# A change to a kernel

A Trainium2 kernel in Tile. Each change is traced through the code before it is run; then its result is given, and at the end why.

## The inputs

From the reference program:

~~~python
D_MODEL = 1024
BATCH = 1
SEQ = 256
DEPTH = 2
MIX_WIDTH = D_MODEL
POOL_WIDTH = MIX_WIDTH // 2
POOL_WINDOWS = (2, 4, 8, 16)
N_POOL_GROUPS = len(POOL_WINDOWS)
POOL_GROUP = POOL_WIDTH // N_POOL_GROUPS
ATTN_WIDTH = MIX_WIDTH - POOL_WIDTH
HEAD_DIM = 64
N_HEADS = ATTN_WIDTH // HEAD_DIM
N_KV_HEADS = 2
GQA_GROUP = N_HEADS // N_KV_HEADS
WINDOW = 128
BLOCK = 128
Q_OFF = POOL_WIDTH
K_OFF = Q_OFF + N_HEADS * HEAD_DIM
V_OFF = K_OFF + N_KV_HEADS * HEAD_DIM
IN_WIDTH = V_OFF + N_KV_HEADS * HEAD_DIM
N_KEYS = 128
N_EXPERTS = N_KEYS * N_KEYS
PEER_HEADS = 8
PEER_TOPK = 16
D_KEY = 256
D_HALF = D_KEY // 2
PEER_CHUNK = 128
RMS_EPS = 1e-6
N_MOD = 6
FOX_HEADS = 8
FOX_HEAD_DIM = 64
FOX_WIDTH = FOX_HEADS * FOX_HEAD_DIM
MLA_HEADS = 8
MLA_NOPE_DIM = 64
MLA_ROPE_DIM = 32
MLA_V_DIM = 64
MLA_WIDTH = MLA_HEADS * MLA_V_DIM
D_MIX = FOX_WIDTH + MLA_WIDTH
Q_LORA_RANK = 256
KV_LORA_RANK = 128
ROPE_THETA = 10000.0
Q_BLOCK = 128
N_GROUPS = 8
EXPERTS_PER_GROUP = 4
def setup_inputs(seed=0):
    out = dict(first_inputs(seed))
    for name, value in second_inputs(seed + 1).items():
        if name != "x":
            out[name + "_2"] = value
    return out
def setup_inputs(seed=0):
    import zlib
    import numpy as np
    out = dict(_drawn_inputs(seed))
    spreads = {}
    factors = {'q_norm_g': 3.276,
     'k_norm_g': 3.165,
     'q_norm_2': 5.29,
     'fox_out_norm_2': 2.86,
     'ffn_norm_2': 2.965,
     'final_norm_2': 2.823}
    for name, (base, spread) in spreads.items():
        noise = np.random.default_rng([zlib.crc32(name.encode()), seed]).standard_normal(out[name].shape)
        drawn = base * np.exp(spread * noise) if base else spread * noise
        out[name] = __import__('jax').numpy.asarray(drawn.astype(out[name].dtype))
    for name, factor in factors.items():
        out[name] = (out[name] * factor).astype(out[name].dtype)
    return out
~~~

## The kernel

This version passes the check below. Parts that the changes do not touch are left out, as marked.

~~~python
import math
from contextlib import ExitStack
import numpy as np
import concourse.bacc as bacc
import concourse.bass as bass
import concourse.tile as tile
from concourse import mybir
from concourse.bass_utils import run_bass_kernel_spmd
F32 = mybir.dt.float32
F32R = mybir.dt.float32r
BF16 = mybir.dt.bfloat16
F16 = mybir.dt.float16
# ... lines 13 to 16 left out
AX = mybir.AxisListType
PSUM = bass.MemoryType.PSUM
P = 128
T = 256
D = 1024
NCH = D // P
L = 2
NEG = -1.0e30
CUT, GCUT = 512, 896
# ... lines 26 to 31 left out
C_ID, C_IOTA, C_TRI, C_STRI, C_ONE = 0, 128, 256, 384, 512
C_MASK, C_IO16, C_IO32, C_SUM = 640, 768, 784, 816
C_EPS, C_N = 856, 864
# ... lines 35 to 79 left out
    heads = np.arange(D)
# ... lines 81 to 111 left out
G_N1, G_N2, G_MIX, G_A2, G_F2, G_O2, G_QL, G_KVL, G_Q, G_K, G_PS, G_NUM = 0, 8, 16, 24, 32, 40, 48, 50, 51, 52, 53, 57
class Kern:
    def __init__(self, tc, a, out, ctx):
        self.tc, self.nc, self.a, self.out = tc, tc.nc, a, out
        nc = self.nc
        self.cp = ctx.enter_context(tc.tile_pool(name="cp", bufs=1))
        self.ps = ctx.enter_context(tc.tile_pool(name="ps", bufs=8, space=PSUM))
        self.x = self.cp.tile([P, 2, D], F32, name="x")
        self.cst = self.cp.tile([P, C_N], F32, name="cst")
        self.gn = self.cp.tile([P, L, G_NUM], F32, name="gn")
        self.A = self.cp.tile([P, AREG], F32, name="A")
        self.hh = self.cp.tile([P, NCH, T], F32R, name="hh")
        self.hl = self.cp.tile([P, NCH, T], F32R, name="hl")
# ... lines 125 to 135 left out
        self.id = self.cst[:, C_ID:C_ID + P]
        self.ones = self.cst[:, C_ONE:C_ONE + 32]
        self.eps = self.cst[:, C_EPS:C_EPS + 1]
    def n(self, s):
        self.uid += 1
        return f"{s}{self.uid}"
    def bank(self, shape=(P, 512)):
        t = self.ps.tile([P, 512], F32, tag="bank", name=self.n("bank"))
        return t
    def ar(self, off, *shape):
        size = int(np.prod(shape))
        t = self.A[:, off:off + size]
        if len(shape) == 1:
            return t
        names = "abcd"[:len(shape)]
        return t.rearrange("p (" + " ".join(names) + ") -> p " + " ".join(names),
                           **{k: v for k, v in zip(names[1:], shape[1:])})
    def split(self, hi, lo, src, scale=None, eng=None, mid=None):
        if scale is None:
            self.nc.scalar.activation(hi, src, AF.Copy)
            if mid:
                mid()
            (eng or self.nc.vector).tensor_tensor(lo, src, hi.bitcast(F32), op=ALU.subtract)
        else:
            self.nc.scalar.activation(hi, src, AF.Copy, scale=scale)
            self.nc.vector.scalar_tensor_tensor(lo, src, scale, hi.bitcast(F32), op0=ALU.mult, op1=ALU.subtract)
    def mm3(self, ps, lh, ll, rh, rl, start, stop):
        mm = self.nc.tensor.matmul
        mm(ps, lh, rh, start=start, stop=False, skip_group_check=True)
        mm(ps, lh, rl, start=False, stop=False, skip_group_check=True)
        mm(ps, ll, rh, start=False, stop=stop, skip_group_check=True)
# ... lines 167 to 171 left out
    def rstd(self, pool, ss, n, width):
        nc = self.nc
        t = pool.tile([P, 2, n], F32, name=self.n("nw"), tag=f"nw{n}", bufs=2)
        a, y = t[:, 0, :], t[:, 1, :]
        nc.scalar.activation(y, ss, AF.Ln, bias=self.eps, scale=1.0 / width)
        nc.scalar.activation(y, y, AF.Exp, scale=-0.5)
        nc.vector.tensor_scalar(ss, ss, 1.0 / width, EPS, op0=ALU.mult, op1=ALU.add)
        nc.vector.scalar_tensor_tensor(a, y, -0.5, y, op0=ALU.mult, op1=ALU.mult)
        nc.vector.tensor_tensor(a, a, ss, op=ALU.mult)
        nc.vector.scalar_tensor_tensor(ss, a, 1.5, y, op0=ALU.add, op1=ALU.mult)
# ... lines 182 to 190 left out
    def make_h(self, pool, tmp, scale, bias=None, hf=None, first=None, mods=None):
        nc = self.nc
        banks = [self.bank() for _ in range(NCH // 2)]
        with self.tc.manual_schedule(engines={nc.vector.engine, nc.scalar.engine}):
            for tb in range(2):
                r = self.norm_stats(pool, tb, tmp[:, 0:512], tmp[:, 768 + 4 * tb:771 + 4 * tb])
                diag = tmp[:, 512 + tb * P:512 + (tb + 1) * P]
                nc.vector.tensor_scalar(diag, self.id, r, None, op0=ALU.mult)
                for ch in range(NCH):
                    q = ch % 2 * 256 + tb * P
                    nc.tensor.matmul(banks[ch // 2][:, q:q + P], self.x[:, tb, ch * P:(ch + 1) * P], diag, start=True,
                                     stop=True, skip_group_check=True)
            def evac(chs):
                for ch in chs:
                    src = hf[:, ch, :] if mods and ch in self.HALVES[1] else banks[ch // 2][:, ch % 2 * 256:ch % 2 * 256 + 256]
                    if bias is None:
                        self.split(self.hh[:, ch, :], self.hl[:, ch, :], src, scale[:, ch:ch + 1])
                    elif ch in (1, 3, 5):
                        nc.scalar.activation(hf[:, ch, :], src, AF.Identity, scale=scale[:, ch:ch + 1],
                                             bias=bias[:, ch:ch + 1])
                    else:
                        nc.vector.tensor_scalar(hf[:, ch, :], src, scale[:, ch:ch + 1], bias[:, ch:ch + 1],
                                                op0=ALU.mult, op1=ALU.add)
                    if bias is not None and ch % 2:
                        s = slice(ch - 1, ch + 1)
                        nc.scalar.activation(self.hh[:, s, :], hf[:, s, :], AF.Copy)
                        (nc.gpsimd if ch in ((3, 5) if mods else (1, 5)) else nc.vector).tensor_tensor(
                            self.hl[:, s, :], hf[:, s, :], self.hh[:, s, :].bitcast(F32), op=ALU.subtract)
            if mods:
                for c2 in (1, 3):
                    nc.scalar.copy(hf[:, 2 * c2:2 * c2 + 2, :], banks[c2].rearrange("p (c t) -> p c t", c=2))
                mods(evac)
                return None
            pre = first()
            evac(range(NCH))
        return pre
    def transposed_y(self, y, tb, half):
        nc = self.nc
        b = self.bank()
        for i in range(4):
            nc.tensor.transpose(b[:, i * P:(i + 1) * P], y[:, tb, (4 * half + i) * P:(4 * half + i + 1) * P], self.id)
        s, ts = slice(4 * half, 4 * half + 4), slice(tb * P, (tb + 1) * P)
        self.split(self.hh[:, s, ts], self.hl[:, s, ts], b.rearrange("p (c t) -> p c t", c=4))
    def split_tile(self, pool, src, width, gain=None, eng=None, mid=None):
        wh = pool.tile([P, width], F32R, name=self.n("wh"), tag="wh", bufs=2)
# ... lines 236 to 242 stand in the diff
            self.mm3(banks[tb][i], self.hh[:, ch, ts], self.hl[:, ch, ts], wh[:, n0:n1], wl[:, n0:n1],
# ... lines 244 to 250 stand in the diff
                    mid()
                for tb in range(2):
                    for i in range(len(groups)):
                        for h in held:
                            product(tb, i, *h)
                        if tb == i == 0 and after and ch in after:
                            after[ch]()
                held = []
    def softmax(self, pool, b, score, prob):
        nc = self.nc
        nh = 8
        nb = b + 1
        nk, hpb = nb * P, 4 // nb
        stat = pool.tile([P, 3, 8], F32, name=self.n("stat"), tag="stat", bufs=4)
        m, negm, sums = (stat[:, i, :] for i in range(3))
        banks = []
        for i in range(nh // hpb):
            bk = self.bank()
            for k in range(hpb):
                score(i * hpb + k, nk, bk[:, k * nk:(k + 1) * nk])
            score(None, nk, (i, hpb, bk))
            nc.vector.tensor_reduce(m[:, i * hpb:(i + 1) * hpb], bk.rearrange("p (h k) -> p h k", h=hpb),
                                    axis=AX.X, op=ALU.max)
            banks.append(bk)
        nc.vector.tensor_scalar(negm, m, -1.0, None, op0=ALU.mult)
        yield
        for h in range(nh):
            nc.scalar.activation(prob[:, h, :nk], banks[h // hpb][:, (h % hpb) * nk:(h % hpb + 1) * nk], AF.Exp,
                                 bias=negm[:, h:h + 1], accum_out=sums[:, h:h + 1])
        nc.vector.reciprocal(sums, sums)
        return sums
    def transposed_probs(self, prob, pt, nb):
        nc = self.nc
        for q in range(8 * nb // 4):
            bk = self.bank()
            for i in range(4):
                h, kb = divmod(q * 4 + i, nb)
                nc.tensor.transpose(bk[:, i * P:(i + 1) * P], prob[:, h, kb * P:(kb + 1) * P], self.id)
            eng = nc.scalar.copy if q % 2 else nc.vector.tensor_copy
            eng(pt[:, q * 4:q * 4 + 4, :], bk.rearrange("p (c t) -> p c t", c=4))
    def attend(self, pool, b, score, vfn, prob, pt, out, sq):
        nc, nh, nb = self.nc, 8, b + 1
        sums = yield from self.softmax(pool, b, score, prob)
        yield
        self.transposed_probs(prob, pt, nb)
        ms = pool.tile([P, 8], F32, name=self.n("ams"), tag="ams", bufs=4)
        po = self.bank()
# ... lines 298 to 302 left out
        heads = lambda t: t.rearrange("p (h d) -> p h d", h=8)
        nc.scalar.activation(sq, po, AF.Square)
        nc.vector.tensor_reduce(ms, heads(sq), axis=AX.X, op=ALU.add)
        nc.vector.tensor_tensor(ms, ms, sums, op=ALU.mult)
        nc.vector.tensor_tensor(ms, ms, sums, op=ALU.mult)
        self.rstd(pool, ms, 8, 64)
        nc.vector.tensor_tensor(sums, sums, ms, op=ALU.mult)
        nc.vector.tensor_tensor(heads(out), heads(po), sums.unsqueeze(2).to_broadcast([P, 8, 64]), op=ALU.mult)
# ... lines 311 to 318 left out
        self.m1, self.m2, self.m3, self.bias = (self.M[:, 512 * i:512 * i + 512] for i in range(4))
# ... lines 320 to 323 left out
        g, ch = divmod(c, NCH)
# ... lines 325 to 329 left out
    def ada_bias(self, l, g, m, eng=None):
# ... lines 331 to 341 left out
        nc, ch = self.nc, c % NCH
# ... lines 343 to 349 left out
        g, ch = divmod(c, NCH)
# ... lines 351 to 367 left out
        tb = self.bank()[:, 0:128 * k]
# ... lines 369 to 385 left out
        g, ch = divmod(c, NCH)
# ... lines 387 to 392 left out
    HALVES = (0, 1, 4, 5), (2, 3, 6, 7)
# ... lines 394 to 411 left out
        tb = self.bank()[:, 0:256]
# ... lines 413 to 422 left out
    def gate_rows(self, m, j0, r, scale=1.0):
# ... lines 424 to 431 left out
    def residual(self, banks, grow=None, tmp=None, f=None):
        nc = self.nc
        for tb in range(2):
            for h in range(2):
                hs = slice(h * 512, (h + 1) * 512)
                if grow is None:
                    nc.vector.tensor_tensor(self.x[:, tb, hs], banks[tb][h], self.x[:, tb, hs], op=ALU.add)
                    continue
                t = tmp[:, h, :]
                if f is None:
                    nc.vector.tensor_tensor(t, banks[tb][h], grow[:, hs], op=ALU.mult)
                else:
                    nc.vector.scalar_tensor_tensor(t, banks[tb][h], f[tb], grow[:, hs], op0=ALU.mult, op1=ALU.mult)
                nc.vector.tensor_tensor(self.x[:, tb, hs], t, self.x[:, tb, hs], op=ALU.add)
    def m1_loads(self, l):
        nc, a, ar = self.nc, self.a, self.ar
        w_in, w_out = ar(8192, NCH, 1280), ar(18432, NCH, D)
# ... lines 449 to 460 left out
    def mixer1(self, l, loads=(), mods=None):
        nc, a, ar = self.nc, self.a, self.ar
        w_in = ar(8192, NCH, 1280)
# ... lines 464 to 470 left out
        bias = ar(1024, 8, T)
# ... lines 472 to 474 left out
        qT = ar(5632, 4, T)
        kT = ar(6656, T)
        p_sb = ar(6912, 2, 512)
        prob = [ar(0, 8, P), ar(8192, 8, T)]
        ptr = [ar(10240, 8, P), ar(12288, 16, P)]
# ... lines 480 to 482 left out
        gn = self.gn[:, l, :]
        act, vec, pl, pe = nc.scalar, nc.vector, nc.gpsimd, nc.tensor
        with self.tc.tile_pool(name=self.n("m1"), bufs=1, reuse_waits="tile") as pool, ExitStack() as man:
# ... lines 486 to 563 left out
                ms = pool.tile([P, 10], F32, name=self.n("ms"), tag="ms", bufs=2)
# ... lines 565 to 592 left out
            def scores(b, heads):
                nk, hpb = (b + 1) * P, 4 // (b + 1)
                for h in heads:
                    kv, j = divmod(h, 4)
                    ks = slice(kv * 64, kv * 64 + 64)
                    pe.matmul(b_s[b][h // hpb][:, h % hpb * nk:(h % hpb + 1) * nk], qT[ks, j, b * P:(b + 1) * P], kT[ks, 0:nk],
                              start=True, stop=True, skip_group_check=True)
            def maxima(b, i):
                nk, hpb = (b + 1) * P, 4 // (b + 1)
                bk, hs = b_s[b][i].rearrange("p (h k) -> p h k", h=hpb), slice(i * hpb, (i + 1) * hpb)
                vec.tensor_tensor(bk, bk, bias[:, hs, 256 - nk:256], op=ALU.add)
                vec.tensor_reduce(m[:, b, hs], bk, axis=AX.X, op=ALU.max)
                vec.scalar_tensor_tensor(negm[:, b, hs], m[:, b, hs], -1.0, nsink[:, hs], op0=ALU.mult, op1=ALU.min)
                vec.tensor_tensor(es[:, b, hs], sink[:, hs], negm[:, b, hs], op=ALU.add)
            def exps(b, heads):
                nk, hpb = (b + 1) * P, 4 // (b + 1)
                for h in heads:
                    act.activation(prob[b][:, h, :], b_s[b][h // hpb][:, h % hpb * nk:(h % hpb + 1) * nk], AF.Exp,
                                   bias=negm[:, b, h:h + 1], accum_out=sums[:, b, h:h + 1])
                hs = slice(heads[0], heads[-1] + 1)
                act.activation(es[:, b, hs], es[:, b, hs], AF.Exp)
# ... lines 614 to 628 left out
            def times_v(b):
                nb, po = b + 1, self.bank()
                pv = ptr[b].rearrange("p (k j b) t -> p k b j t", k=2, b=nb)
                for kb in range(nb):
                    for kv in range(2):
                        ks = slice(64 * kv, 64 * kv + 64)
                        pe.matmul(po[ks, :], v_sb[:, kb, ks], pv[:, kv, kb], start=kb == 0, stop=kb == nb - 1,
                                  skip_group_check=True, tile_position=(0, 64 * kv))
                return po
# ... lines 638 to 669 left out
            def out_proj(chs, pre, mid=None):
                bs = [[self.bank() for _ in range(2)] for _ in range(2)]
                self.token_proj(pool, lambda ch: w_out[:, ch, :], chs, (chs[0], chs[-1]), [(0, 512), (512, 1024)], bs, pre=pre, mid=mid,
                                gain=gn[:, G_MIX:G_MIX + 8])
                return bs
# ... lines 675 to 759 left out
    def peer(self, l, hook=None):
        nc, a, ar = self.nc, self.a, self.ar
# ... lines 762 to 771 left out
        m1, free = self.m1, self.M[:, 1024:2048]
# ... lines 773 to 775 left out
        with self.tc.tile_pool(name=self.n("pe"), bufs=1, reuse_waits="tile") as pool:
# ... lines 777 to 781 left out
                wh = pool.tile([P, D], F32R, name=self.n("wh"), tag="wh", bufs=2)
                wl = pool.tile([P, D], F32R, name=self.n("wl"), tag="wl", bufs=2)
# ... lines 784 to 901 left out
            def scores(j):
                nonlocal sbanks
                if j % 4 == 0:
                    sbanks = [self.bank(), self.bank()]
                for tb in range(2):
                    nc.tensor.matmul(sbanks[tb][:, (j % 4) * P:(j % 4 + 1) * P], q[:, tb * P:(tb + 1) * P],
                                     sk[:, j % 2, :], start=True, stop=True, skip_group_check=True)
# ... lines 909 to 982 left out
            for i1 in range(P):
# ... lines 984 to 989 left out
                if i1 != P - 2:
                    for tb in range(2):
                        ts = slice(tb * P, (tb + 1) * P)
                        for h in range(2):
                            hs = slice(h * 512, (h + 1) * 512)
                            for i, ac, wh, wl in held:
                                self.mm3(banks[tb][h], ac[:, 0, ts], ac[:, 1, ts], wh[:, hs], wl[:, hs], i == 0, i == P - 1)
                    held = []
                if hook:
                    hook(i1)
            self.residual(banks, grow, ar(off + D, 2, 512))
    def rope_tables(self):
        nc, a = self.nc, self.a
        self.rcos = self.cp.tile([P, 2, 32], F32, name="rcos")
        self.rsin = self.cp.tile([P, 2, 32], F32, name="rsin")
        with self.tc.tile_pool(name="rope", bufs=1, reuse_waits="tile") as pool:
# ... lines 1006 to 1017 left out
            nc.vector.tensor_scalar(k, k, big, None, op0=ALU.subtract)
            rest = 2 * math.pi
            for i in range(8):
                e = 2.0 ** (math.floor(math.log2(abs(rest))) - 5)
                part = math.floor(rest / e) * e
                rest -= part
                nc.vector.scalar_tensor_tensor(ang, k, -part, ang, op0=ALU.mult, op1=ALU.add)
            top = 3.1415925
            nc.vector.tensor_scalar(ang, ang, top, -top, op0=ALU.min, op1=ALU.max)
            nc.scalar.activation(self.rsin[:, :, 16:32], ang, AF.Sin)
            nc.vector.tensor_scalar(self.rsin[:, :, 0:16], self.rsin[:, :, 16:32], -1.0, None, op0=ALU.mult)
            nc.vector.scalar_tensor_tensor(ang, ang, -1.0, ang, op0=ALU.mult, op1=ALU.max)
# ... lines 1030 to 1038 stand in the diff
        nc.vector.tensor_tensor(v, v, cos, op=ALU.mult)
        nc.vector.tensor_tensor(v, v, t, op=ALU.add)
    def m2_loads(self, l):
        nc, a, ar = self.nc, self.a, self.ar
        w_r, wqk, w_o = ar(0, NCH, 936), ar(7488, 8, D), ar(18432, NCH, D)
        def rows(dst, src, ch):
            return lambda: nc.sync.dma_start(dst[:, ch:ch + 2, :],
                                             src[l, ch * P:(ch + 2) * P, :].rearrange("(c p) n -> p c n", p=P))
        def qk(j):
            return lambda: nc.sync.dma_start(wqk[:, j:j + 2, :],
                                             a["w2qk"][l, j:j + 2].rearrange("j p c n -> p j (c n)"))
        def lat():
            nc.sync.dma_start(ar(15680, 2, 768), a["w_uq"][l].rearrange("(c p) n -> p c n", p=P))
            nc.sync.dma_start(ar(17216, D), a["w_ukv"][l].rearrange("p s h d -> p (s h d)"))
        return ([(30 + 4 * ch, rows(w_r, a["w2r"], ch)) for ch in range(0, NCH, 2)] +
                [(62 + 4 * j, qk(j)) for j in range(0, 8, 2)] + [(92, lat)] +
                [(96 + 4 * ch, rows(w_o, a["w_o"], ch)) for ch in range(0, NCH, 2)])
    def mixer2(self, l):
        nc, a, ar = self.nc, self.a, self.ar
        w_r = ar(0, NCH, 936)
        wqk = ar(7488, 8, D)
        w_uq = ar(15680, 2, 768)
        w_ukv = ar(17216, D)
        w_o = ar(18432, NCH, D)
        y = ar(26624, 2, D)
        cT = ar(26624, 3, T)
        cn = ar(27392, 2, 384)
# ... lines 1066 to 1248 stand in the diff
                self.ar((16384, 22528, 4096, 10240)[i], 2, D) if i < 4 else
                self.M[:, 0:2 * D].rearrange("p (c n) -> p c n", c=2) if i < 5 else self.dn)
    def moe_load(self, l, i, parts=(0, 1), chs=None):
        p, r = divmod(i, 8)
        e, s = divmod(r, 2)
        ex = (2 * p + s) * 4 + e
        for k in parts:
            w, src = self.moe_slot(i)[k], self.a[("w_gu", "w_dn")[k]][l, ex]
            if i == 31 and k:
                for n in range(2):
                    self.nc.sync.dma_start(w[:, :, n * 512:(n + 1) * 512], src[:, :, n * 512:(n + 1) * 512])
                continue
            n = len(chs) if chs else NCH // 2 if i == 31 else w.shape[1]
            for c in chs[:1] if chs else range(0, w.shape[1], n):
                self.nc.sync.dma_start(w[:, c:c + n], src[:, c:c + n])
    def router(self, pool, l):
# ... lines 1265 to 1268 left out
        nc.vector.tensor_tensor(wrt, wrt, self.gn[:, l, G_F2:G_F2 + 8].unsqueeze(2).to_broadcast([P, NCH, 40]), op=ALU.mult)
        self.split(self.wr[:, :, 0:40], self.wr[:, :, 40:80], wrt)
    def moe(self, l, after=()):
        nc, a, ar, tc = self.nc, self.a, self.ar, self.tc
        gn = self.gn[:, l, :]
        cst = self.cst
        with tc.tile_pool(name=self.n("moe"), bufs=1, reuse_waits="tile") as pool:
            self.dn = pool.tile([P, 2, D], F32, name="dn")
            self.moe_load(l, 5)
            tri = pool.tile([P, 2, P], BF16, name="tri")
            nc.gpsimd.tensor_copy(tri, cst[:, C_STRI:C_STRI + 2 * P].rearrange("p (a b) -> p a b", a=2))
            th = pool.tile([P, NCH, T], F32R, name="th", tag="th")
            tl = pool.tile([P, NCH, T], F32R, name="tl", tag="tl")
            ss = pool.tile([P, 3, 2], F32, name="ss")
            xs = pool.tile([P, D], F32, name="xs", tag="pmT")
            xh = self.hh.rearrange("p c t -> p (c t)").rearrange("p (b d) -> p b d", b=2)
            xl = self.hl.rearrange("p c t -> p (c t)").rearrange("p (b d) -> p b d", b=2)
            man = ExitStack()
# ... lines 1287 to 1537 left out
    def final(self):
        nc = self.nc
        with self.tc.tile_pool(name="fin", bufs=1, reuse_waits="tile") as pool:
# ... lines 1541 to 1544 left out
                ss = pool.tile([P, 3], F32, name=self.n("ss"))
# ... lines 1546 to 1577 left out
def body(tc, a, out, phases=ALL):
    with ExitStack() as ctx, ExitStack() as rp:
# ... lines 1580 to 1583 left out
        for n, ph in enumerate(phases):
# ... lines 1585 to 1617 left out
            elif ph[:2] == "m2":
# ... lines 1619 to 1622 left out
                k.router(rp.enter_context(tc.tile_pool(name=k.n("rt"), bufs=1, reuse_waits="tile")), l)
                k.mixer2(l)
            elif ph[:3] == "moe":
                if first:
                    k.router(rp.enter_context(tc.tile_pool(name=k.n("rt"), bufs=1, reuse_waits="tile")), l)
# ... lines 1628 to 1645 left out
~~~

## The check

Each version is built for the chip and then run in the instruction-level simulator with its race detector on. The run must end, and the outputs must be finite and agree with the reference within bounds. A version can fail by a data race, a semaphore race, a deadlock, NaN or inf, wrong values, a read of memory that it has not written, or a refusal by the build. The simulator fills memory that was never written with NaN and refuses most reads of bytes that still belong to an earlier tile. Tile gives a tile its slot at its first write; tiles of one tag take their slots in the order in which the code first writes them, while other ready work may be reordered; a deadlock over slots is found when the kernel is built. The race detector takes semaphore waits and drains, with what follows from them, as order. Queue order serves between TensorE's matmuls and transposes, except in the row-tile case below; on another engine it does not order a compute instruction's write after an earlier compute instruction's read, whatever the distance. It also counts as data races, when nothing orders them, two engines on one PSUM bank and 32-partition quadrant, reads included; two matmuls from different row tiles of one tiling mode into one bank and quadrant; and two Pool instructions in which different Q7 cores both read or both write the same 16 partitions, the cores being counted from each operand's start partition. A wait on an engine's compute instruction covers its earlier compute instructions. Most reads of SBUF or PSUM bytes last written under another tensor's name are refused, padding included.

## Change 1, to the kernel above

~~~diff
--- before.py
+++ after.py
@@ -236,7 +236,8 @@
         wl = pool.tile([P, width], F32R, name=self.n("wl"), tag="wl", bufs=2)
         self.split(wh, wl, src, gain, eng, mid)
         return wh, wl
-    def token_proj(self, pool, wsrc, chs, ends, groups, banks, width=None, gain=None, pre=None, mid=None, after=None):
+    def token_proj(self, pool, wsrc, chs, ends, groups, banks, width=None, gain=None, pre=None, mid=None, after=None,
+                   tile=None):
         width = width or groups[-1][1]
         def product(tb, i, ch, wh, wl):
             ts, (n0, n1) = slice(tb * P, (tb + 1) * P), groups[i]
@@ -244,7 +245,7 @@
                      ch == ends[0], ch == ends[1])
         held = []
         for ch in chs:
-            held.append((ch, *(pre.pop(0) if pre else
+            held.append((ch, *(pre.pop(0) if pre else tile(ch) if tile else
                                self.split_tile(pool, wsrc(ch), width, None if gain is None else gain[:, ch:ch + 1]))))
             if ch != ends[1] - 1:
                 if mid and len(held) == 2:
@@ -1030,9 +1031,8 @@
             nc.vector.tensor_scalar(ang, ang, -1.0, math.pi / 2, op0=ALU.mult, op1=ALU.add)
             nc.scalar.activation(self.rcos[:, :, 0:16], ang, AF.Sin)
             nc.vector.tensor_copy(self.rcos[:, :, 16:32], self.rcos[:, :, 0:16])
-    def rotate(self, pool, v, cos, sin, tag):
+    def rotate(self, t, v, cos, sin):
         nc = self.nc
-        t = pool.tile([P, v.shape[1], 32], F32, name=self.n("rot"), tag="rot" + tag)
         for i in range(2):
             o, s = slice(16 * i, 16 * i + 16), slice(16 - 16 * i, 32 - 16 * i)
             nc.vector.tensor_tensor(t[:, :, o], v[:, :, s], sin[:, :, o], op=ALU.mult)
@@ -1066,183 +1066,285 @@
         dT = self.A[0:8, 28160:28672].rearrange("p (s t) -> p s t", s=2)
         qF, kF = ar(28672, 8, T), ar(30720, 8, T)
         qM, kM = ar(0, 8, T), ar(2048, 8, T)
-        prob = [ar(4096, 8, 256), ar(6144, 8, 256)]
-        ptr = [ar(8192, 16, P), ar(10240, 16, P)]
+        kp = ar(7168, 2, 96)
+        qt = ar(13632, 2, 8, 96)
+        prob = [[ar(4096, 8, P), ar(5120, 8, T)], [ar(10560, 8, P), ar(11584, 8, T)]]
+        ptr = [[ar(7488, 8, P), ar(8512, 16, P)], [ar(7488, 8, P), ar(13632, 16, P)]]
+        sq = ar(15680, 4, 512)
         gn = self.gn[:, l, :]
-        with self.tc.tile_pool(name=self.n("m2"), bufs=1, reuse_waits="tile") as pool:
+        act, vec, pl, pe = nc.scalar, nc.vector, nc.gpsimd, nc.tensor
+        with self.tc.tile_pool(name=self.n("m2"), bufs=1, reuse_waits="tile") as pool, ExitStack() as man:
             bf = pool.tile([P, 8], F32, name="bf")
-            nc.scalar.dma_start(bf, a["b_f"][l].to_broadcast([P, 8]))
+            act.dma_start(bf, a["b_f"][l].to_broadcast([P, 8]))
             vF = pool.tile([P, 2, 512], F32, name="vF")
             vM = pool.tile([P, 2, 512], F32, name="vM")
-            nc.gpsimd.memset(kp := pool.tile([P, 2, 96], F32, name="kp"), 0.0)
-            pre = self.make_h(pool, ar(26624, 776), gn[:, G_A2:G_A2 + 8], first=lambda: self.split_tile(pool, w_r[:, 0, :], 936))
-            banks = [[self.bank(), self.bank()[:, 0:424]] for _ in range(2)]
-            self.token_proj(pool, lambda ch: w_r[:, ch, :], range(NCH), (0, 7), [(0, 512), (512, 936)], banks, pre=[pre])
-            nc.gpsimd.memset(qF[64:66, :, :], 1.0)
-            nc.gpsimd.memset(kF[64:66, :, :], 1.0)
+            def wsplit(src, n=D, cut=None):
+                wh, wl = (pool.tile([P, D], F32R, name=self.n(s), tag=s, bufs=3)[:, 0:n] for s in ("wh", "wl"))
+                cut = n // 2 if cut is None else cut
+                act.activation(wh, src, AF.Copy)
+                for eng, c0, c1 in ((vec, 0, cut), (pl, cut, n)):
+                    if c0 < c1:
+                        eng.tensor_tensor(wl[:, c0:c1], src[:, c0:c1], wh[:, c0:c1].bitcast(F32), op=ALU.subtract)
+                return wh, wl
+            pre = self.make_h(pool, ar(26624, 776), gn[:, G_A2:G_A2 + 8], first=lambda: wsplit(w_r[:, 0, :], 936, 936))
+            free = [self.bank() for _ in range(8)]
+            take, give = lambda: free.pop(0), free.append
+            banks = [[take(), take()] for _ in range(2)]
+            order = (0, 4, 1, 5, 2, 6, 3, 7)
+            tiles = [(wqk[:, j, :], D) for j in order] + [(w_uq[:, 0, :], 768), (w_uq[:, 1, :], 768), (w_ukv, D)]
+            ready = []
+            def ahead():
+                if tiles:
+                    ready.append(wsplit(*tiles.pop(0)))
+            def w_in(ch):
+                return w_r[:, ch, :]
+            self.token_proj(pool, w_in, range(NCH), (0, 7), [(512, 936), (0, 512)], [[b[0][:, 0:424], b[1]] for b in banks],
+                            pre=[pre], mid=ahead, tile=lambda ch: wsplit(w_in(ch), 936, 936))
+            man.enter_context(self.tc.manual_schedule(engines={e.engine for e in (act, vec, pl, pe)}))
+            pl.memset(qF[64:66, :, :], 1.0)
+            pl.memset(kF[64:66, :, :], 1.0)
+            pl.memset(kp, 0.0)
             ch_, cl_ = (pool.tile([P, 3, T], F32R, name=s) for s in ("cTh", "cTl"))
-            br = [banks[0][1], banks[1][1]]
+            br = [banks[0][0], banks[1][0]]
             def latents():
-                for tb in range(2):
-                    nc.scalar.copy(vF[:, tb, :], banks[tb][0])
+                z = pool.tile([P, 3, 2, 8], F32, name="z")
                 ss = pool.tile([P, 2, 2], F32, name="css")
                 for tb in range(2):
-                    nc.scalar.activation(cn[:, tb, 0:256], br[tb][:, 0:256], AF.Square, accum_out=ss[:, tb, 0:1])
-                    nc.scalar.activation(cn[:, tb, 256:384], br[tb][:, 256:384], AF.Square, accum_out=ss[:, tb, 1:2])
-                nc.vector.tensor_scalar(ss[:, :, 1], ss[:, :, 1], 2.0, None, op0=ALU.mult)
+                    vec.tensor_tensor(z[:, 0, tb], br[tb][:, 416:424], bf, op=ALU.add)
+                vec.scalar_tensor_tensor(z[:, 1], z[:, 0], -1.0, z[:, 0], op0=ALU.mult, op1=ALU.min)
+                act.activation(z[:, 1], z[:, 1], AF.Exp)
+                act.activation(z[:, 2], z[:, 1], AF.Ln, bias=1.0)
+                vec.tensor_scalar(z[:, 0], z[:, 0], 0.0, None, op0=ALU.min)
+                vec.tensor_tensor(z[:, 0], z[:, 0], z[:, 2], op=ALU.subtract)
+                lf = z[:, 0]
+                for tb in range(2):
+                    act.activation(cn[:, tb, 0:256], br[tb][:, 0:256], AF.Square, accum_out=ss[:, tb, 0:1])
+                    act.activation(cn[:, tb, 256:384], br[tb][:, 256:384], AF.Square, accum_out=ss[:, tb, 1:2])
+                vec.tensor_scalar(ss[:, :, 1], ss[:, :, 1], 2.0, None, op0=ALU.mult)
                 yield
+                bd = take()
+                tri = self.cst[:, C_TRI:C_TRI + P]
+                pe.matmul(bd[0:8, 0:P], lf[:, 0, :], tri, start=True, stop=True, skip_group_check=True)
+                pe.matmul(bd[0:8, P:256], lf[:, 0, :], self.cst[:, C_ONE:C_ONE + P], start=True, stop=False,
+                          skip_group_check=True)
+                pe.matmul(bd[0:8, P:256], lf[:, 1, :], tri, start=False, stop=True, skip_group_check=True)
+                vec.tensor_copy(dT[:, 0, :], bd[0:8, 0:256])
+                vec.tensor_scalar(dT[:, 1, :], bd[0:8, 0:256], -1.0, None, op0=ALU.mult)
+                give(bd)
+                pl.dma_start(qF[65:66, :, :], dT[:, 0, :])
+                pl.dma_start(kF[64:65, :, :], dT[:, 1, :])
                 self.rstd(pool, ss.rearrange("p a b -> p (a b)"), 4, 256)
                 yield
-                nc.vector.tensor_scalar(cn[:, 0, 0:256], br[0][:, 0:256], ss[:, 0, 0:1], None, op0=ALU.mult)
-                nc.vector.tensor_scalar(cn[:, 0, 256:384], br[0][:, 256:384], ss[:, 0, 1:2], None, op0=ALU.mult)
-                nc.scalar.activation(cn[:, 1, 0:256], br[1][:, 0:256], AF.Copy, scale=ss[:, 1, 0:1])
-                nc.scalar.activation(cn[:, 1, 256:384], br[1][:, 256:384], AF.Copy, scale=ss[:, 1, 1:2])
+                for tb in range(2):
+                    act.copy(kp[:, tb, 64:96], br[tb][:, 384:416])
+                vec.tensor_scalar(cn[:, 0, 0:256], br[0][:, 0:256], ss[:, 0, 0:1], None, op0=ALU.mult)
+                vec.tensor_scalar(cn[:, 0, 256:384], br[0][:, 256:384], ss[:, 0, 1:2], None, op0=ALU.mult)
+                act.activation(cn[:, 1, 0:256], br[1][:, 0:256], AF.Copy, scale=ss[:, 1, 0:1])
+                act.activation(cn[:, 1, 256:384], br[1][:, 256:384], AF.Copy, scale=ss[:, 1, 1:2])
+                for tb in range(2):
+                    act.copy(vF[:, tb, :], banks[tb][1])
+                    give(banks[tb][0])
+                    give(banks[tb][1])
                 yield
-                z = pool.tile([P, 3, 2, 8], F32, name="z")
-                for tb in range(2):
-                    nc.vector.tensor_tensor(z[:, 0, tb], br[tb][:, 416:424], bf, op=ALU.add)
-                    nc.scalar.copy(kp[:, tb, 64:96], br[tb][:, 384:416])
-                nc.vector.scalar_tensor_tensor(z[:, 1], z[:, 0], -1.0, z[:, 0], op0=ALU.mult, op1=ALU.min)
-                nc.scalar.activation(z[:, 1], z[:, 1], AF.Exp)
-                nc.scalar.activation(z[:, 2], z[:, 1], AF.Ln, bias=1.0)
-                nc.vector.tensor_scalar(z[:, 0], z[:, 0], 0.0, None, op0=ALU.min)
-                nc.vector.tensor_tensor(z[:, 0], z[:, 0], z[:, 2], op=ALU.subtract)
-                lf = z[:, 0]
-                yield
-                bd = self.bank()
-                tri = self.cst[:, C_TRI:C_TRI + P]
-                nc.tensor.matmul(bd[0:8, 0:P], lf[:, 0, :], tri, start=True, stop=True, skip_group_check=True)
-                nc.tensor.matmul(bd[0:8, P:256], lf[:, 0, :], self.cst[:, C_ONE:C_ONE + P], start=True, stop=False,
-                                 skip_group_check=True)
-                nc.tensor.matmul(bd[0:8, P:256], lf[:, 1, :], tri, start=False, stop=True, skip_group_check=True)
-                nc.vector.tensor_copy(dT[:, 0, :], bd[0:8, 0:256])
-                nc.vector.tensor_scalar(dT[:, 1, :], bd[0:8, 0:256], -1.0, None, op0=ALU.mult)
-                nc.gpsimd.dma_start(qF[65:66, :, :], dT[:, 0, :])
-                nc.gpsimd.dma_start(kF[64:65, :, :], dT[:, 1, :])
-                yield
-                self.rotate(pool, kp[:, :, 64:96], self.rcos, self.rsin, "k")
+                self.rotate(kp[:, :, 0:32], kp[:, :, 64:96], self.rcos, self.rsin)
                 yield
                 for tb in range(2):
                     ts = slice(tb * P, (tb + 1) * P)
-                    b = self.bank()
+                    b = take()
                     for i in range(3):
-                        nc.tensor.transpose(b[:, i * P:(i + 1) * P], cn[:, tb, i * P:(i + 1) * P], self.id)
-                    nc.tensor.transpose(b[0:96, 384:512], kp[:, tb, :], self.id)
-                    nc.vector.tensor_tensor(cT[:, :, ts], b[:, 0:384].rearrange("p (c t) -> p c t", c=3),
-                                            gn[:, G_QL:G_QL + 3].unsqueeze(2).to_broadcast([P, 3, P]), op=ALU.mult)
-                    nc.scalar.copy(kM[64:96, :, ts], b[64:96, 384:512].unsqueeze(1).to_broadcast([32, 8, P]))
+                        pe.transpose(b[:, i * P:(i + 1) * P], cn[:, tb, i * P:(i + 1) * P], self.id)
+                    pe.transpose(b[0:96, 384:512], kp[:, tb, :], self.id)
+                    vec.tensor_tensor(cT[:, :, ts], b[:, 0:384].rearrange("p (c t) -> p c t", c=3),
+                                      gn[:, G_QL:G_QL + 3].unsqueeze(2).to_broadcast([P, 3, P]), op=ALU.mult)
+                    act.copy(kM[64:96, :, ts], b[64:96, 384:512].unsqueeze(1).to_broadcast([32, 8, P]))
+                    give(b)
                     yield
                 self.split(ch_, cl_, cT)
                 yield
-            def wsplit(src, n=D):
-                wh = pool.tile([P, D], F32R, name=self.n("wh"), tag="wh", bufs=2)
-                wl = pool.tile([P, D], F32R, name=self.n("wl"), tag="wl", bufs=2)
-                self.split(wh[:, 0:n], wl[:, 0:n], src)
-                return wh, wl
+            stat = [[pool.tile([P, 4, 8], F32, name=self.n("stat")) for _ in range(2)] for _ in range(2)]
+            sb = [[{}, {}], [{}, {}]]
+            qkv = [(qF, kF, 66, vF), (qM, kM, 96, vM)]
+            def scores(k, b, heads):
+                qT, kT, kd, _ = qkv[k]
+                nk, hpb = (b + 1) * P, 4 // (b + 1)
+                for h in heads:
+                    if h % hpb == 0:
+                        sb[k][b][h // hpb] = take()
+                    pe.matmul(sb[k][b][h // hpb][:, h % hpb * nk:(h % hpb + 1) * nk], qT[0:kd, h, b * P:(b + 1) * P],
+                              kT[0:kd, h, 0:nk], start=True, stop=True, skip_group_check=True)
+            def maxima(k, b, heads):
+                nk, hpb = (b + 1) * P, 4 // (b + 1)
+                m, negm = stat[k][b][:, 0], stat[k][b][:, 1]
+                for h in heads[::hpb]:
+                    bk, hs = sb[k][b][h // hpb].rearrange("p (h k) -> p h k", h=hpb), slice(h, h + hpb)
+                    vec.tensor_tensor(bk[:, :, nk - P:nk], bk[:, :, nk - P:nk],
+                                      self.cst[:, C_MASK:C_MASK + P].unsqueeze(1).to_broadcast([P, hpb, P]), op=ALU.add)
+                    vec.tensor_reduce(m[:, hs], bk, axis=AX.X, op=ALU.max)
+                    vec.tensor_scalar(negm[:, hs], m[:, hs], -1.0, None, op0=ALU.mult)
+            def exps(k, b, heads):
+                nk, hpb = (b + 1) * P, 4 // (b + 1)
+                for h in heads:
+                    bk = sb[k][b][h // hpb]
+                    act.activation(prob[k][b][:, h, :], bk[:, h % hpb * nk:(h % hpb + 1) * nk], AF.Exp,
+                                   bias=stat[k][b][:, 1, h:h + 1], accum_out=stat[k][b][:, 2, h:h + 1])
+                    if h % hpb == hpb - 1:
+                        give(bk)
+            def turn(k, b):
+                for q in range(2 * (b + 1)):
+                    bk = take()
+                    for i in range(4):
+                        h, kb = divmod(q * 4 + i, b + 1)
+                        pe.transpose(bk[:, i * P:(i + 1) * P], prob[k][b][:, h, kb * P:(kb + 1) * P], self.id)
+                    (act.copy if q % 2 else vec.tensor_copy)(ptr[k][b][:, q * 4:q * 4 + 4, :],
+                                                             bk.rearrange("p (c t) -> p c t", c=4))
+                    give(bk)
+            po = {}
+            def times_v(k, b):
+                nb, bk = b + 1, take()
+                for h in range(8):
+                    for kb in range(nb):
+                        pe.matmul(bk[:, h * 64:(h + 1) * 64], ptr[k][b][:, h * nb + kb, :], qkv[k][3][:, kb, h * 64:(h + 1) * 64],
+                                  start=kb == 0, stop=kb == nb - 1, skip_group_check=True)
+                po[k, b] = bk
+            def normed(k, b):
+                heads = lambda t: t.rearrange("p (h d) -> p h d", h=8)
+                s, bk = sq[:, 2 * k + b], po[k, b]
+                sums, ms = stat[k][b][:, 2], stat[k][b][:, 3]
+                act.activation(s, bk, AF.Square)
+                vec.reciprocal(sums, sums)
+                vec.tensor_reduce(ms, heads(s), axis=AX.X, op=ALU.add)
+                vec.tensor_tensor(ms, ms, sums, op=ALU.mult)
+                vec.tensor_tensor(ms, ms, sums, op=ALU.mult)
+                self.rstd(pool, ms, 8, 64)
+                vec.tensor_tensor(sums, sums, ms, op=ALU.mult)
+                vec.tensor_tensor(heads(y[:, b, 512 * k:512 * k + 512]), heads(bk), sums.unsqueeze(2).to_broadcast([P, 8, 64]),
+                                  op=ALU.mult)
+                give(bk)
+            def turn_y(k, b):
+                bk, ts = take(), slice(b * P, (b + 1) * P)
+                for i in range(4):
+                    pe.transpose(bk[:, i * P:(i + 1) * P], y[:, b, (4 * k + i) * P:(4 * k + i + 1) * P], self.id)
+                for i in range(4):
+                    g = gn[:, G_O2 + 4 * k + i:G_O2 + 4 * k + i + 1]
+                    act.activation(self.hh[:, 4 * k + i, ts], bk[:, i * P:(i + 1) * P], AF.Copy, scale=g)
+                for i in range(4):
+                    g = gn[:, G_O2 + 4 * k + i:G_O2 + 4 * k + i + 1]
+                    vec.scalar_tensor_tensor(self.hl[:, 4 * k + i, ts], bk[:, i * P:(i + 1) * P], g,
+                                             self.hh[:, 4 * k + i, ts].bitcast(F32), op0=ALU.mult, op1=ALU.subtract)
+                give(bk)
             lat = latents()
-            nxt = wsplit(wqk[:, 0, :])
-            for j in range(8):
-                wh, wl = nxt
-                if j < 7:
-                    nxt = wsplit(wqk[:, j + 1, :])
-                b = self.bank()[:, 0:256]
+            next(lat)
+            for n, j in enumerate(order):
+                wh, wl = ready.pop(0)
+                ahead()
+                b = take()
                 for ch in range(NCH):
                     cs = slice(ch * P, (ch + 1) * P)
-                    self.mm3(b, wh[:, cs], wl[:, cs], self.hh[:, ch, :], self.hl[:, ch, :], ch == 0, ch == NCH - 1)
-                next(lat, None)
-                if j:
-                    next(lat, None)
+                    self.mm3(b[:, 0:256], wh[:, cs], wl[:, cs], self.hh[:, ch, :], self.hl[:, ch, :], ch == 0, ch == NCH - 1)
                 dst, s = (qF, 0.125) if j < 4 else (kF, 1.0)
                 h = 2 * (j % 4)
-                nc.scalar.activation(dst[0:64, h, :], b[0:64, :], AF.Copy, scale=s)
-                nc.vector.tensor_scalar(dst[0:64, h + 1, :], b[64:128, :], s, None, op0=ALU.mult)
+                act.activation(dst[0:64, h, :], b[0:64, 0:256], AF.Copy, scale=s)
+                vec.tensor_scalar(dst[0:64, h + 1, :], b[64:128, 0:256], s, None, op0=ALU.mult)
+                give(b)
+                if n % 2 == 0 and n:
+                    scores(0, 1, range(n - 2, n))
+                    if n == 4:
+                        scores(0, 0, range(4))
+                elif n > 1:
+                    maxima(0, 1, range(n - 3, n - 1))
+                    exps(0, 1, range(n - 3, n - 1))
+                    if n == 5:
+                        maxima(0, 0, range(4))
+                        exps(0, 0, range(4))
+                next(lat, None)
             for _ in lat:
                 pass
-            def make_score(qT, kT, kd, b):
-                def score(h, nk, dst):
-                    if h is not None:
-                        nc.tensor.matmul(dst, qT[0:kd, h, b * P:(b + 1) * P], kT[0:kd, h, 0:nk], start=True, stop=True,
-                                         skip_group_check=True)
-                        return
-                    _, hpb, bk = dst
-                    s = bk.rearrange("p (h k) -> p h k", h=hpb)[:, :, nk - P:nk]
-                    nc.vector.tensor_tensor(
-                        s, s, self.cst[:, C_MASK:C_MASK + P].unsqueeze(1).to_broadcast([P, hpb, P]), op=ALU.add)
-                return score
-            def att(qT, kT, kd, v, off, b):
-                return self.attend(pool, b, make_score(qT, kT, kd, b), lambda h, kb: v[:, kb, h * 64:(h + 1) * 64],
-                                   prob[b], ptr[b], y[:, b, off:off + 512], ar(12288 + off + 1024 * b, 512))
-            f0, f1 = att(qF, kF, 66, vF, 0, 0), att(qF, kF, 66, vF, 0, 1)
-            m0, m1 = att(qM, kM, 96, vM, 512, 0), att(qM, kM, 96, vM, 512, 1)
-            qb = [[self.bank()[:, 0:384] for _ in range(2)] for _ in range(2)]
+            qb = [[take() for _ in range(2)] for _ in range(2)]
             for c in range(2):
-                wh, wl = wsplit(w_uq[:, c, :], 768)
+                wh, wl = ready.pop(0)
+                ahead()
                 for tb in range(2):
                     ts = slice(tb * P, (tb + 1) * P)
                     for i in range(2):
                         s = slice(384 * i, 384 * i + 384)
-                        self.mm3(qb[tb][i], ch_[:, c, ts], cl_[:, c, ts], wh[:, s], wl[:, s], c == 0, c == 1)
-            wh, wl = wsplit(w_ukv)
-            qts = []
+                        self.mm3(qb[tb][i][:, 0:384], ch_[:, c, ts], cl_[:, c, ts], wh[:, s], wl[:, s], c == 0, c == 1)
+                if c == 0:
+                    scores(0, 1, range(6, 8))
+                    scores(0, 0, range(4, 8))
+            maxima(0, 1, range(6, 8))
+            maxima(0, 0, range(4, 8))
             for tb in range(2):
-                qt = pool.tile([P, 8, 96], F32, name=self.n("qt"), tag="qt", bufs=2)
                 for i in range(2):
-                    nc.scalar.copy(qt[:, 4 * i:4 * i + 4, :], qb[tb][i].rearrange("p (h d) -> p h d", h=4))
-                qts.append(qt)
-            next(f0)
+                    act.copy(qt[:, tb, 4 * i:4 * i + 4, :], qb[tb][i][:, 0:384].rearrange("p (h d) -> p h d", h=4))
+                    give(qb[tb][i])
+            exps(0, 1, range(6, 8))
+            exps(0, 0, range(4, 8))
+            wh, wl = ready.pop(0)
             for tb in range(2):
                 ts = slice(tb * P, (tb + 1) * P)
-                b = self.bank()
+                b = take()
                 self.mm3(b, ch_[:, 2, ts], cl_[:, 2, ts], wh[:, 512:1024], wl[:, 512:1024], True, True)
-                nc.scalar.copy(vM[:, tb, :], b)
+                act.copy(vM[:, tb, :], b)
+                give(b)
+            for tb in range(2):
+                self.rotate(ar(17728 + 256 * tb, 8, 32), qt[:, tb, :, 64:96], self.rcos[:, tb, :].unsqueeze(1).to_broadcast([P, 8, 32]),
+                            self.rsin[:, tb, :].unsqueeze(1).to_broadcast([P, 8, 32]))
             for j in range(4):
-                b = self.bank()[:, 0:256]
-                self.mm3(b, wh[:, j * P:(j + 1) * P], wl[:, j * P:(j + 1) * P], ch_[:, 2, :], cl_[:, 2, :], True, True)
-                nc.scalar.copy(kM[0:64, 2 * j, :], b[0:64, :])
-                nc.vector.tensor_copy(kM[0:64, 2 * j + 1, :], b[64:128, :])
-            next(f0)
+                b = take()
+                self.mm3(b[:, 0:256], wh[:, j * P:(j + 1) * P], wl[:, j * P:(j + 1) * P], ch_[:, 2, :], cl_[:, 2, :], True, True)
+                act.copy(kM[0:64, 2 * j, :], b[0:64, 0:256])
+                vec.tensor_copy(kM[0:64, 2 * j + 1, :], b[64:128, 0:256])
+                give(b)
+            turn(0, 0)
             for tb in range(2):
                 ts = slice(tb * P, (tb + 1) * P)
-                qt = qts[tb]
-                self.rotate(pool, qt[:, :, 64:96], self.rcos[:, tb, :].unsqueeze(1).to_broadcast([P, 8, 32]),
-                            self.rsin[:, tb, :].unsqueeze(1).to_broadcast([P, 8, 32]), "q")
                 for i in range(2):
-                    b = self.bank()
+                    b = take()
                     for h in range(4):
-                        nc.tensor.transpose(b[0:96, h * P:(h + 1) * P], qt[:, 4 * i + h, :], self.id)
-                    nc.scalar.activation(qM[0:96, 4 * i:4 * i + 4, ts], b[0:96, :].rearrange("p (h t) -> p h t", h=4),
-                                         AF.Copy, scale=96 ** -0.5)
-                if tb == 0:
-                    next(f1)
-            next(f1)
-            next(f0)
-            next(m0)
-            next(f0)
-            next(f1)
-            next(m0)
-            self.transposed_y(y, 0, 0)
-            next(m1)
-            next(f1)
-            next(m0)
-            next(m1)
-            self.transposed_y(y, 1, 0)
-            self.moe_load(l, 0)
-            next(m0)
-            next(m1)
-            self.transposed_y(y, 0, 1)
-            next(m1)
+                        pe.transpose(b[0:96, h * P:(h + 1) * P], qt[:, tb, 4 * i + h, :], self.id)
+                    act.activation(qM[0:96, 4 * i:4 * i + 4, ts], b[0:96, :].rearrange("p (h t) -> p h t", h=4),
+                                   AF.Copy, scale=96 ** -0.5)
+                    give(b)
+            times_v(0, 0)
+            turn(0, 1)
+            scores(1, 0, range(8))
+            normed(0, 0)
+            maxima(1, 0, range(8))
+            times_v(0, 1)
+            exps(1, 0, range(8))
+            scores(1, 1, range(4))
+            maxima(1, 1, range(4))
+            normed(0, 1)
+            turn_y(0, 0)
+            exps(1, 1, range(4))
+            scores(1, 1, range(4, 8))
+            turn(1, 0)
+            maxima(1, 1, range(4, 8))
+            exps(1, 1, range(4, 8))
+            self.moe_load(l, 0, (0,))
+            pre = [wsplit(w_o[:, ch, :], D, 0) for ch in range(2)]
+            turn_y(0, 1)
+            times_v(1, 0)
+            normed(1, 0)
+            ob = [[take() for _ in range(2)] for _ in range(2)]
+            def out_proj(chs, pre):
+                self.token_proj(pool, None, chs, (0, 7), [(0, 512), (512, 1024)], ob, pre=pre,
+                                tile=lambda ch: wsplit(w_o[:, ch, :], D, 0))
+            out_proj(range(2), pre)
+            turn(1, 1)
+            pre = [wsplit(w_o[:, ch, :], D, 0) for ch in range(2, 4)]
+            times_v(1, 1)
             self.moe_load(l, 2)
             self.moe_load(l, 3)
-            banks = [[self.bank(), self.bank()] for _ in range(2)]
-            def out_proj(chs):
-                self.token_proj(pool, lambda ch: w_o[:, ch, :], chs, (0, 7), [(0, 512), (512, 1024)], banks,
-                                gain=gn[:, G_O2:G_O2 + 8])
-            out_proj(range(4))
+            normed(1, 1)
+            self.moe_load(l, 0, (1,))
+            turn_y(1, 0)
+            out_proj(range(2, 4), pre)
+            turn_y(1, 1)
+            out_proj(range(4, NCH), [])
+            self.moe_load(l, 1)
             self.moe_load(l, 4)
-            self.transposed_y(y, 1, 1)
-            out_proj(range(4, NCH))
-            self.moe_load(l, 1)
-            self.residual(banks)
+            self.residual(ob)
     def moe_slot(self, i):
         i %= 6
         return (self.ar((28672, 18432, 0, 6144, 12288, 24576)[i], NCH, 512),
~~~

### Trace

1. Hunks in order.
- `token_proj` gains `tile=None` and picks `pre.pop(0) if pre else tile(ch) if tile else ...`.
- `rotate` takes its scratch `t` from the caller.
- `mixer2`: `kp`, `qt`, `sq` and the rotation scratch move into `A`. `prob`/`ptr` become four regions each. `wh`/`wl` go to 3 buffers. Eight PSUM tiles circulate through `take`/`give`. Everything after the input projection is under `manual_schedule`. Scores, exps, transposes, `times_v`, `normed` and `turn_y` are interleaved by hand. `G_O2` moves from the weights to `turn_y`. `moe_load` calls move.

2. `token_proj`. For the input projection `chs` is 0..7 and `ends` is (0,7). Trip 0 uses `pre`, and trips 1 to 5 use one tile each. Trip 6 only holds, because `ch != ends[1] - 1` is false. Trip 7 has two held, so `mid` runs `ahead` once, before the products. Live `wh` tiles are then 6, 7 and the first `wqk` tile: exactly three of `bufs=3`. Groups are `[(512, 936), (0, 512)]` with `b[0][:, 0:424]` and `b[1]`, so `banks[tb][0]` holds columns 512..935 and `banks[tb][1]` the fox values. `br` and the `vF` copy follow that swap.

3. Does `ready` run dry? `tiles` has 8+2+1 = 11 entries. `ahead` runs once in `token_proj`, 8 times in the QK loop and twice in the `w_uq` loop: 11. Pops are 8, 2, then one for `w_ukv`: 11. At each `ahead` in the loops only the popped tile is still to be used, so a slot frees from uses already emitted. For `w_o`, two `pre` tiles, then `out_proj(range(2), pre)`, then two more; chunks 6 and 7 need two. No slot cycle arises.

4. PSUM list, can `free.pop(0)` meet an empty list? Eight minus four input banks leaves 4. n=0 borrows one, and `latents` borrows `bd`: 4 again. At n=1 the third segment gives four: 8. n=2 takes one score bank (7), and n=3 gives it back. n=4 takes two (6), n=5 returns both, n=6 takes one and n=7 returns it. `qb` takes 4 (4 left), and scores at `c == 0` take 2 (2 left). The `qt` copies and `exps` bring it to 8. Later lows: `times_v(0, 0)` plus `scores(1, 0)` leave 5. `ob` leaves 4, and `times_v(1, 1)` leaves 3. It never empties. Each list entry is a single tile with `bufs=8`; `make_h`'s four banks have their last reads before, so all eight slots can be had.

5. Is a bank given before its last read? `banks[tb][0]` is read by z, Squares, `kp` copies and the cn scaling, all before `give` in segment three. `exps` gives a bank at `h % hpb == hpb - 1`, its last head. `normed` reads `po` twice and then gives. A given bank is the same tile, so later writes depend on those reads through Tile's tracking, which also serializes engines in one bank.

6. Do scores read rows not yet written? `order` is 0,4,1,5,..., so after n=1 heads 0,1 exist in both `qF` and `kF`. n=2 scores heads 0,1; n=4 heads 2,3 and block 0 heads 0..3; n=6 heads 4,5; `c == 0` heads 6,7 and block 0 heads 4..7. Rows 64 and 65 come from the two memsets after `token_proj` and the DMAs in the segment run at the end of n=0. All precede n=2. `latents` has seven yields: one before the loop, the rest consumed by n=0..5, and it finishes at n=6, before `ch_` is used.

7. The map of `A`, in floats. `w_r` 0..7488, `wqk` 7488..15680, `w_uq` ..17216, `w_ukv` ..18240. `qM`/`kM` 0..4096. `prob[0]` 4096..5120 and 5120..7168. `kp` 7168..7360. `ptr[0]` 7488..8512 and 8512..10560. `prob[1]` 10560..11584 and 11584..13632. `qt` 13632..15168, `ptr[1][1]` 13632..15680. `sq` 15680..17728, rotation scratch 17728..18240.
- `exps(0, ...)` inside the loop writes only the spent `w_r`, and stops at 7168, where `kp` starts.
- `qt` lies on `wqk` j=6, split before the loop ended.
- Scratch lies on `w_ukv`, whose `wsplit` was emitted at c=1, before `rotate`.
- `turn(1, 0)` reuses 7488, after `times_v(0, 0)`. `turn(1, 1)` covers `qt` after the `qM` transposes.
All of it is one tile `A`, so names do not change, and Tile tracks each hazard.

8. Expert loads. Slot 0's first part, 28672..32768, comes after the last fox scores. Slot 2, 0..6144, and slot 3, 6144..12288, come after `turn(1, 1)`, the last `prob` reader, and `times_v(1, 1)`. Slot 0's second part, 16384..18432, follows `normed(1, 1)`, whose `sq` is 17216..17728. Slot 1, 18432..24576, follows the last `w_o` split. Slot 4, 12288..16384, follows them all. No live bytes are overwritten.

9. Values. `rotate(kp[:, :, 0:32], kp[:, :, 64:96], ...)` leaves scratch in `kp` columns 0..31; the transpose puts them in rows 0..31, and only `b[64:96, 384:512]` is read. `turn_y` scales chunk `4 * k + i` with `G_O2 + 4 * k + i`, matching `y` columns 512k + 128i, and `wsplit` of `w_o` has no gain, so the product carries it once. `hh` chunks 0..3 are complete for both token blocks before `out_proj(range(2), pre)`, and 4..7 before the last call. `sums` is inverted after all eight exps.

10. Legality. Pool gets only SBUF operands: `src`, `wh`, `wl`, and those of the memsets and of its two DMAs. Vector instructions have one PSUM tensor input at most: `bk` with the mask, `bk` with `hh`, `bk` with `sums`. `times_v` completes each head's two-step group before the next `start`, so clearing the bits of the bank harms no open sum. Every contraction starts at partition 0, so no second row tile appears.

11. Space. One more `wh` and `wl` adds 8192 bytes. Gone are two `qt` of 3072, `kp` 768, `rotk` 256 and `rotq` 1024: 8192. Four `stat` of 128 replace four of 96 and four `ams` of 32: 512 each. The printed pool total is unchanged.

12. Pool's cores. `pl.memset(qF[64:66, :, :], 1.0)` and its twin count cores from partition 64, while the neighbouring `wsplit` subtraction and `pl.memset(kp, 0.0)` count from 0. Could different cores write partitions 64..79 unordered? Their bytes differ. The Trainium skill's GPSIMD page says consecutive Pool instructions are no barrier between cores and names a hazard for bytes another core wrote; here no bytes are shared. The check's wording speaks of partitions, so a remnant of doubt stays; no printed line adds a wait between them.

13. Manual order. Each of the four listed engines follows the written order, and every wait points to something written earlier, including Pool's two DMAs behind `dT`, whose matmuls need only `lf` and constants written before. No cycle follows.

14. Weighing. No certain fault was found. The riskiest new access is `kp` inside `w_r` beside `prob[0][1]`, closed by `ar(5120, 8, T)` ending at 7168 and by the split of the last `w_r` chunk being emitted first. The leading residual risk is the Pool memset pair of step 12, a data race if it counts. The forecast is a pass.

Verdict before the run: it passes the check (chance of passing: 74 in 100).

### Result

The version passed the check.

## Why change 1 passed

A near version was refused by the build:

~~~text
ValueError: Not enough space for pool "m23010" with 40.25 kb per partition, max_allocated=0 in MemoryType.SB. There was 39.5625 kb per partition left
  Pool allocated at kernel.py:1077
  line 1745, in kernel: body(tc, a, out)
  line 1681, in body: with ExitStack() as ctx, ExitStack() as rp:
~~~

From that version to this one:

~~~diff
--- before.py
+++ after.py
@@ -1032,7 +1032,6 @@
             nc.scalar.activation(self.rcos[:, :, 0:16], ang, AF.Sin)
             nc.vector.tensor_copy(self.rcos[:, :, 16:32], self.rcos[:, :, 0:16])
-    def rotate(self, pool, v, cos, sin, tag):
+    def rotate(self, t, v, cos, sin):
         nc = self.nc
-        t = pool.tile([P, v.shape[1], 32], F32, name=self.n("rot"), tag="rot" + tag)
         for i in range(2):
             o, s = slice(16 * i, 16 * i + 16), slice(16 - 16 * i, 32 - 16 * i)
@@ -1148,5 +1147,5 @@
                     give(banks[tb][1])
                 yield
-                self.rotate(pool, kp[:, :, 64:96], self.rcos, self.rsin, "k")
+                self.rotate(kp[:, :, 0:32], kp[:, :, 64:96], self.rcos, self.rsin)
                 yield
                 for tb in range(2):
@@ -1289,6 +1288,6 @@
                 give(b)
             for tb in range(2):
-                self.rotate(pool, qt[:, tb, :, 64:96], self.rcos[:, tb, :].unsqueeze(1).to_broadcast([P, 8, 32]),
-                            self.rsin[:, tb, :].unsqueeze(1).to_broadcast([P, 8, 32]), "q")
+                self.rotate(ar(17728 + 256 * tb, 8, 32), qt[:, tb, :, 64:96], self.rcos[:, tb, :].unsqueeze(1).to_broadcast([P, 8, 32]),
+                            self.rsin[:, tb, :].unsqueeze(1).to_broadcast([P, 8, 32]))
             for j in range(4):
                 b = take()
@@ -1323,5 +1322,5 @@
             maxima(1, 1, range(4, 8))
             exps(1, 1, range(4, 8))
-            self.moe_load(l, 0)
+            self.moe_load(l, 0, (0,))
             pre = [wsplit(w_o[:, ch, :], D, 0) for ch in range(2)]
             turn_y(0, 1)
@@ -1339,4 +1338,5 @@
             self.moe_load(l, 3)
             normed(1, 1)
+            self.moe_load(l, 0, (1,))
             turn_y(1, 0)
             out_proj(range(2, 4), pre)
~~~

The tightest place is SBUF space. Raising `wh` and `wl` to `bufs=3` adds two 4096-byte buffers, 8192 bytes per partition. Removing two `qt` of 3072, `kp` of 768 and the rotation scratch of 256 and 1024 frees exactly 8192.

The near version still had `t = pool.tile([P, v.shape[1], 32], F32, ...)` in `rotate`, under tags `"rotk"` (2·32·4 = 256 bytes) and `"rotq"` (8·32·4 = 1024). The message gives 40.25 KiB wanted and 39.5625 left, 704 bytes short. Dropping 1280 bytes gives 39.0 KiB, which fits with 576 to spare. The deciding rule, that a pool must fit in what is left per partition, comes from the message. The kernel before the change could keep this scratch in the pool, since `wh` and `wl` had two buffers there.

The scratch now needs bytes that are dead. For `kp` it is columns 0..31, and only `b[64:96, 384:512]` is read after the transpose. For `qt` it is `ar(17728 + 256 * tb, 8, 32)`, floats 17728..18240 inside `w_ukv`, whose `wsplit` is emitted at c=1, before `rotate`. `A` stays one tile, so no tile name changes and Tile orders the overlap.

The split of `self.moe_load(l, 0)` in the diff is no part of the space repair. By the printed code, the undivided load would put slot 0's second part at 16384..18432 before `normed(1, 0)` and `normed(1, 1)` write `sq` at 16704..17728, over the loaded weights. The build stopped the near version before any run could show this.

The trace in hindsight. The forecast was right. Step 11 decided it: its 8192 against 8192 bytes recounts correctly and includes the 1280 bytes that the near version lacked. Step 7 closed the scratch inside `w_ukv`, and step 9 the scratch inside `kp`.

Step 7 is false where it says "`qt` lies on `wqk` j=6": floats 13632..15168 cover j=6 (13632..14656) and the first 512 of j=7 (14656..15680). The j=7 split is emitted at n=6, before `qt` is written. Step 1 is false where it says that `sq` moves into `A`: it was already there, at `ar(12288 + off + 1024 * b, 512)`, and only its place changes. Its four regions for `ptr` are three, because `ptr[0][0]` and `ptr[1][0]` share 7488..8512. Neither slip bears on the forecast.

The result settles step 12's doubt for the checker only: the Pool memset pair drew no race. The chip was not run.

To carry over. When a change deepens a weight tag's buffering in a nearly full pool, add up every tile it removes, scratch tiles made inside helpers included, against the bytes added. Then check that the scratch's new place holds only data whose last read is already emitted.
